# A change to a kernel

A Trainium2 kernel in Tile. Each change is traced through the code before it is run; then its result is given, and at the end why.

## The inputs

From the reference program:

~~~python
D_MODEL = 1024
BATCH = 1
SEQ = 1024
DEPTH = 1
CHUNK = 64
EPS = 1e-6
N_MOD = 6
D_HGRN = 512
D_S5 = 256
D_LRU = 256
D_MIX = D_HGRN + D_S5 + D_LRU
HGRN_HEADS = 4
HGRN_DK = D_HGRN // HGRN_HEADS
S5_GROUP = 16
S5_GROUPS = D_S5 // S5_GROUP
S5_STATE = 64
S5_DT_MIN = 0.001
S5_DT_MAX = 0.1
LRU_BLOCKS = 4
LRU_BLOCK = D_LRU // LRU_BLOCKS
CONV_W = 4
LRU_C = 8.0
PEER_HEADS = 8
N_KEYS = 128
N_EXPERTS = N_KEYS * N_KEYS
PEER_DQ = 256
PEER_TOPK = 16
PEER_BLOCK = 128
IN_COLS = 4 * D_HGRN + D_S5 + 2 * D_LRU
IN_SPLITS = (D_HGRN, 2 * D_HGRN, 3 * D_HGRN, 4 * D_HGRN, 4 * D_HGRN + D_S5, 4 * D_HGRN + D_S5 + D_LRU)
kernel_name = 'hybrid_hgrn2_s5_rglru_peer_adaln'
~~~

The reference program's inputs, by name, type and shape:

~~~text
x: float32 [1, 1024, 1024]
c: float32 [1, 1024]
w_mod: float32 [1, 1024, 6144]
b_mod: float32 [1, 6144]
g_mix: float32 [1, 1024]
w_in: float32 [1, 1024, 2816]
hgrn_lb_logits: float32 [1, 512]
s5_a_re: float32 [1, 16, 64]
s5_a_im: float32 [1, 16, 64]
s5_b_re: float32 [1, 16, 64, 16]
s5_b_im: float32 [1, 16, 64, 16]
s5_c_re: float32 [1, 16, 16, 64]
s5_c_im: float32 [1, 16, 16, 64]
s5_log_dt: float32 [1, 16]
s5_d: float32 [1, 256]
s5_w_glu: float32 [1, 256, 256]
s5_b_glu: float32 [1, 256]
lru_conv_w: float32 [1, 4, 256]
lru_conv_b: float32 [1, 256]
lru_w_a: float32 [1, 4, 64, 64]
lru_b_a: float32 [1, 256]
lru_w_x: float32 [1, 4, 64, 64]
lru_b_x: float32 [1, 256]
lru_lambda: float32 [1, 256]
g_branch: float32 [1, 1024]
w_out: float32 [1, 1024, 1024]
g_ffn: float32 [1, 1024]
peer_w_q: float32 [1, 1024, 2048]
peer_sub_keys: float32 [1, 2, 128, 128]
peer_u: float32 [1, 16384, 1024]
peer_v: float32 [1, 16384, 1024]
g_final: float32 [1024]
~~~

## The kernel

This version passes the check below. Parts that the changes do not touch are left out, as marked.

~~~python
from contextlib import ExitStack
from itertools import chain
import math
import concourse.bass as bass
import concourse.tile as tile
from concourse import mybir
from concourse._compat import with_exitstack
from concourse.masks import make_identity
F32 = mybir.dt.float32
I32 = mybir.dt.int32
U32 = mybir.dt.uint32
U8 = mybir.dt.uint8
F32R = mybir.dt.float32r
AF = mybir.ActivationFunctionType
OP = mybir.AluOpType
AX = mybir.AxisListType
SEQ = 1024
DM = 1024
KT = DM // 128
EPS = 1e-6
BLOCKS = [2, 2, 2, 2]
NTILE = SEQ // 128
DSET = [2,3,4,5]
ND = len(DSET) * 128
TBM = 256
GT = 16
GA = 8
AGB = 2
SB = 4
OB = 2
GK = 2
PS = 2
PW = 3
DEFER = ()
LM = 1
T4S = 4
S5G = ()
RTG = ()
RTS = ()
OHB = 1
GPRI = [0, 0, 500, 900]
SCP = 3
RSB = 2
PRI = 3000
UP = {}
SG = 8
SB4 = 4
WB = 8
NQ = 4
UHB = 2
UB = 3
WPB = 3
MV = (2, 0)
GT2 = 1
PORD = 1
PSTEP = 2
RF = 4
RB = 5
XO = [0, 0, 0, 0, 0]
XS = 1
XE = [0, 0, 0, 0]
PAD = 192
HRN = 2
EB = 3
PLAN = [("F", 0), ("P", 0, None), ("F", 1), ("F", 2), ("G", 4), ("P", None, 0), ("P", 1, None), ("F", 3), ("D",), ("R",), ("P", None, 1), ("P", 6, None), ("P", 7, 6), ("P", None, 7), ("E",)]
NH = 4
HP = 8
TOPK = 16
NS = HP * TOPK
NK = 128
CANDS = [(a, TOPK // (a + 1)) for a in range(TOPK)]
NCAND = sum(n for _, n in CANDS)
SEG8 = [((0, 8, 1), 0), ((8, 4, 1), 16), ((12, 2, 1), 24), ((14, 2, 1), 29), ((16, 1, 1), 33), ((17, 3, 2), 36)]
NC8 = 20
NEG = -3.0e38
COL_Q, COL_F, COL_I, COL_G, COL_U, COL_X, COL_Z = 0, 512, 1024, 1536, 2048, 2304, 2560
VECS = [("c", 8), ("b_mod", 48), ("g_mix", 8), ("g_branch", 8), ("g_ffn", 8), ("hgrn_lb_logits", 4),
        ("s5_d", 2), ("s5_b_glu", 2), ("lru_conv_b", 2), ("lru_b_a", 2), ("lru_b_x", 2),
        ("lru_lambda", 2), ("lru_conv_w", 8), ("s5_a_re", 8), ("s5_a_im", 8)]
@with_exitstack
def trunk(ctx, tc, x, c, w_mod, b_mod, g_mix, w_in, hgrn_lb_logits, s5_a_re, s5_a_im, s5_b_re, s5_b_im,
          s5_c_re, s5_c_im, s5_log_dt, s5_d, s5_w_glu, s5_b_glu, lru_conv_w, lru_conv_b,
          lru_w_a, lru_b_a, lru_w_x, lru_b_x, lru_lambda, g_branch, w_out, g_ffn,
          peer_w_q, peer_sub_keys, peer_u, peer_v, g_final, out):
    nc = tc.nc
    V, S, G, P_, D = nc.vector, nc.scalar, nc.gpsimd, nc.tensor, nc.sync
    src = {"c": c, "b_mod": b_mod, "g_mix": g_mix, "g_branch": g_branch, "g_ffn": g_ffn,
           "hgrn_lb_logits": hgrn_lb_logits, "s5_d": s5_d, "s5_b_glu": s5_b_glu, "lru_conv_b": lru_conv_b,
           "lru_b_a": lru_b_a, "lru_b_x": lru_b_x, "lru_lambda": lru_lambda, "lru_conv_w": lru_conv_w,
           "s5_a_re": s5_a_re, "s5_a_im": s5_a_im}
    x, w_mod, w_in, w_out, w_q = x[0], w_mod[0], w_in[0], w_out[0], peer_w_q[0]
    u_tab, v_tab, out = peer_u[0], peer_v[0], out[0]
    keep = ctx.enter_context(tc.tile_pool(name="keep", bufs=1))
    pk_ = ctx.enter_context(tc.tile_pool(name="pk", bufs=2))
    rp = ctx.enter_context(tc.tile_pool(name="rp", bufs=RF))
    rctx, fctx = ExitStack(), ExitStack()
    rows_, more, turn = [rp] * RF, [], [0]
    sm = rctx.enter_context(tc.tile_pool(name="sm", bufs=2))
    wp = rctx.enter_context(tc.tile_pool(name="wp", bufs=WPB))
    hp_ = rctx.enter_context(tc.tile_pool(name="hp", bufs=2))
    ps = fctx.enter_context(tc.tile_pool(name="ps", bufs=PS, space=bass.MemoryType.PSUM))
    pg_ = fctx.enter_context(tc.tile_pool(name="pg", bufs=GK, space=bass.MemoryType.PSUM))
    ph = fctx.enter_context(tc.tile_pool(name="ph", bufs=1, space=bass.MemoryType.PSUM))
    pw = fctx.enter_context(tc.tile_pool(name="pw", bufs=PW, space=bass.MemoryType.PSUM))
    const = fctx.enter_context(tc.tile_pool(name="const", bufs=1))
    pp = fctx.enter_context(tc.tile_pool(name="pp", bufs=1))
    t2 = fctx.enter_context(tc.tile_pool(name="t2", bufs=2))
    gp = fctx.enter_context(tc.tile_pool(name="gp", bufs=1))
    sfp = fctx.enter_context(tc.tile_pool(name="sf", bufs=2))
    def bank():
        return ps.tile([128, 512], F32, name="bank")
    def T4():
        return t2.tile([128, 1024], F32, name="s5", bufs=SB)
    def T2():
        return t2.tile([128, 512], F32, name="t2")
    def TS():
        return T4()[:, 0:512]
    def CS():
        return t2.tile([128, 2, TBM], F32, name="lr", bufs=4).rearrange("p a t -> p (a t)")
    def tile_n(pool, name, shape, n, **kw):
        return pool.tile([128] + shape[:-1] + [TBM], F32, name=name, **kw)[(slice(None),) * len(shape) + (slice(0, n),)]
    def mm(o, l, r, st, sp):
        P_.matmul(o, l, r, start=st, stop=sp)
    ident = keep.tile([128, 128], F32, name="ident")
    make_identity(nc, ident)
    ones = const.tile([128, 128], F32, name="ones")
    V.memset(ones, 1.0)
    epsc = keep.tile([128, 1], F32, name="epsc")
    V.memset(epsc, EPS)
    iof = keep.tile([128, 128], F32, name="iof")
    G.iota(iof, [[1, 128]], base=0, channel_multiplier=0, allow_small_or_imprecise_dtypes=True)
    rows = TS()[:, 0:128]
    V.memset(rows, 0.0)
    col = {}
    r0 = 0
    for nm, n in VECS:
        ap = src[nm]
        if nm == "lru_conv_w":
            ap = ap[0].rearrange("w (k p) -> (w k) p", p=128)
        elif nm in ("s5_a_re", "s5_a_im"):
            ap = ap[0].rearrange("(k two) s -> k (two s)", two=2)
        else:
            ap = ap.rearrange("o (k p) -> (o k) p", p=128)
        S.dma_start(out=rows[r0:r0 + n], in_=ap)
        col[nm] = r0
        r0 += n
    cols = const.tile([128, 128], F32, name="cols")
    b0 = bank()
    P_.transpose(b0[:, 0:128], rows, ident)
    V.tensor_copy(cols, b0[:, 0:128])
    def cv(nm, i=0, n=None):
        a = col[nm] + i
        return cols[:, a:a + (1 if n is None else n)]
    cond = const.tile([128, KT], F32, name="cond")
    S.activation(cond, cv("c", 0, 8), AF.Silu)
    mod = const.tile([128, 48], F32, name="mod")
    def load_w4(w, k0, c0):
        t = wp.tile([128, 4, 256], F32, name="w")
        D.dma_start(out=t, in_=w[k0 * 128:(k0 + 4) * 128, c0:c0 + 256].rearrange("(k p) n -> p k n", p=128))
        return t
    def load_w2(w, k0, c0):
        t = wp.tile([128, 2, 512], F32, name="w")
        D.dma_start(out=t, in_=w[k0 * 128:(k0 + 2) * 128, c0:c0 + 512].rearrange("(k p) n -> p k n", p=128))
        return t
    def mod_rows(a, nv):
        pm = bank()
        sv = None
        for k0 in range(0, KT, 2):
            w = load_w2(w_mod, k0, a * 128)
            for k in range(2):
                ck = cond[:, k0 + k:k0 + k + 1]
                if k0 + k < KT - nv:
                    mm(pm, ck.to_broadcast([128, 128]), w[:, k], k0 + k == 0, k0 + k == KT - 1)
                elif sv is None:
                    sv = T2()
                    V.tensor_scalar(sv, w[:, k], ck, None, op0=OP.mult)
                else:
                    V.scalar_tensor_tensor(sv, w[:, k], ck, sv, op0=OP.mult, op1=OP.add)
        if nv:
            mm(pm, ones, sv, False, True)
        return pm
    def mod_cols(a):
        pm = mod_rows(a, MV[0] if a < 16 else MV[1])
        for i in range(4):
            jk = TS()[:, 0:128]
            V.scalar_tensor_tensor(jk, pm[:, i * 128:i * 128 + 128], 1.0, ident, op0=OP.mult, op1=OP.mult,
                                   accum_out=mod[:, a + i:a + i + 1])
        V.tensor_tensor(mod[:, a:a + 4], mod[:, a:a + 4], cv("b_mod", a, 4), OP.add)
    gmod = const.tile([128, KT], F32, name="gmod")
    def load_x(t, q=D):
        xt = T4()
        q.dma_start(out=xt, in_=x[t * 128:(t + 1) * 128])
        return xt
    def rstd_rows(ss, n, p=""):
        sm_ = pk_ if p else sfp
        r = sm_.tile([128, 1], F32, name=p + "rs")
        S.activation(r, ss, AF.Sqrt, bias=epsc, scale=1.0 / n)
        r2 = sm_.tile([128, 1], F32, name=p + "rs2")
        V.reciprocal(r2, r)
        return r2
    def rstd_newton(ss, n, m=1):
        nw = pk_.tile([128, 3, 4], F32, name="nw")
        a, y, t = [nw[:, i, 0:m] for i in range(3)]
        V.tensor_scalar(a, ss, 1.0 / n, EPS, op0=OP.mult, op1=OP.add)
        V.tensor_single_scalar(t.bitcast(I32), a.bitcast(I32), 1, OP.arith_shift_right)
        V.tensor_scalar(y.bitcast(I32), t.bitcast(I32), -1.0, float(0x5F3759DF), op0=OP.mult, op1=OP.add)
        for _ in range(4):
            V.tensor_tensor(t, y, y, OP.mult)
            V.tensor_tensor(t, t, a, OP.mult)
            V.tensor_scalar(t, t, -0.5, 1.5, op0=OP.mult, op1=OP.add)
            V.tensor_tensor(y, y, t, OP.mult)
        return y
    def sumsq(xt, scr, p=""):
        ss = (pk_ if p else sfp).tile([128, 1], F32, name=p + "ss")
        S.activation(scr, xt, AF.Square, accum_out=ss)
        return ss
    lbt = const.tile([128, 4, 4], F32, name="lbt")
    lg = cv("hgrn_lb_logits", 0, 4)
    V.tensor_tensor(lbt[:, 0], lg, lg, OP.subtract)
    S.activation(lbt[:, 1], lbt[:, 0], AF.Exp)
    V.reciprocal(lbt[:, 2], lbt[:, 1])
    V.tensor_tensor(lbt[:, 3], lbt[:, 1], lbt[:, 2], OP.mult)
    lb = const.tile([128, 4], F32, name="lb")
    V.tensor_tensor(lb, lbt[:, 3], lbt[:, 3], OP.subtract)
    lb1 = const.tile([128, 4], F32, name="lb1")
    V.tensor_scalar(lb1, lb, -1.0, 1.0, op0=OP.mult, op1=OP.add)
    state = const.tile([128, NH, 128], F32, name="state")
    V.memset(state, 0.0)
    s5s = const.tile([128, 2, 8], F32, name="s5s")
    V.memset(s5s, 0.0)
    xc_tail = const.tile([128, 2, 3], F32, name="xc_tail")
    V.memset(xc_tail, 0.0)
    lru_h = const.tile([128, 2], F32, name="lru_h")
    V.memset(lru_h, 0.0)
    bcast = {}
    x1d = tc.dram_tile([SEQ, DM], F32, name="x1d")
    h2r = tc.dram_tile([SEQ, DM], F32, name="h2r")
    h2d = tc.dram_tile([128, KT, ND], F32, name="h2d")
    gd = tc.dram_tile([ND // GT, 128, NK, GT], F32, name="gd")
    gff = const.tile([128, KT], F32, name="gff")
    def bc_row(nm, a):
        t = (keep if nm == "gt2" else const).tile([128, DM], F32, name=nm)
        for half in range(2):
            hs = slice(half * 512, half * 512 + 512)
            c0 = a * 128 + half * 512
            br = T2()
            D.dma_start(out=br, in_=b_mod[:, c0:c0 + 512].to_broadcast([128, 512]))
            V.tensor_tensor(t[:, hs], mod_rows(a + 4 * half, MV[1]), br, OP.add)
            yield
        bcast[nm] = t
    def late_mod():
        yield from bc_row("gt1", 16)
        for a in (24, 28, 32, 36):
            mod_cols(a)
            yield
        V.scalar_tensor_tensor(gff, mod[:, 32:40], 1.0, cv("g_ffn", 0, 8), op0=OP.add, op1=OP.mult)
    def branch_norm(y, ks, n):
        TB = y[0].shape[-1]
        nt = TB // 128
        pb = bank()
        for i, k in enumerate(ks):
            s_ = TS()[:, 0:TB]
            S.activation(s_, y[k], AF.Square)
            for j in range(nt):
                P_.matmul(pb[:, j:j + 1], s_[:, j * 128:j * 128 + 128], ones[:, 0:1], start=i + j == 0,
                          stop=i == len(ks) - 1, skip_group_check=True)
        r = inv_rows(pb[:, 0:nt], n)
        for k in ks:
            V.scalar_tensor_tensor(y[k], y[k], cv("g_branch", k), r, op0=OP.mult, op1=OP.mult)
    def inv_rows(sums, n):
        nt = sums.shape[-1]
        rc_ = sfp.tile([128, 4], F32, name="rc")[:, 0:nt]
        S.activation(rc_, sums, AF.Sqrt, bias=epsc, scale=1.0 / n)
        V.reciprocal(rc_, rc_)
        r = bank()
        for j in range(nt):
            mm(r[:, j * 128:j * 128 + 128], rc_[:, j:j + 1].to_broadcast([128, 128]), ident, True, True)
        return r[:, 0:nt * 128]
    def norm_x(xt):
        xn = T4()
        r = rstd_rows(sumsq(xt, xn), DM)
        S.activation(xn, xt, AF.Copy, scale=r)
        return xn
    def norm_T(xn, hT, j, sc_, sh_):
        for half in range(2):
            bk = bank()
            for k in range(4):
                kk = 4 * half + k
                P_.transpose(bk[:, k * 128:k * 128 + 128], xn[:, kk * 128:kk * 128 + 128], ident)
            for k in range(4):
                kk = 4 * half + k
                S.activation(hT[:, kk, j * 128:j * 128 + 128], bk[:, k * 128:k * 128 + 128], AF.Identity,
                             bias=sh_[:, kk:kk + 1], scale=sc_[:, kk:kk + 1])
    later, side, later_done = [], [], [0]
    def front(t0, NT):
        TB = 128 * NT
# ... lines 297 to 303 left out
        def proj(c0):
            bk = bank()[:, 0:2 * TB].rearrange("p (i t) -> p i t", i=2)
            for k0 in (0, 4):
                w = load_w4(w_in, k0, c0)
                for i in range(2):
                    for k in range(4):
                        P_.matmul(bk[:, i], w[:, k, i * 128:i * 128 + 128], hT[:, k0 + k], start=k0 + i + k == 0,
                                  stop=k0 + k == KT - 1, skip_group_check=True)
            return bk
# ... lines 313 to 315 left out
        v = pp.tile([128, TBM // 128, 512], F32, name="v")
        u = tile_n(pp, "u", [2, TB], TB)
        xc = pp.tile([128, 2, TBM + 3], F32, name="xc")[:, :, 0:TB + 3]
        zg = tile_n(pp, "zg", [2, TB], TB)
        yield
        E_ = G if t0 in S5G else V
        def s5_parts():
# ... lines 323 to 334 left out
            for ri in range(2):
                pb = pw.tile([128, 512], F32, name="wq").rearrange("p (k n) -> p k n", k=8)[:, :, 0:n]
# ... lines 337 to 447 left out
        for cc in range(NT):
            sc_ = t2.tile([128, NH, 128], F32, name="scT", bufs=2)
            G.memset(sc_, 0.0)
            scT.append(sc_)
        def level(m):
# ... lines 453 to 456 left out
            for cc in range(NT):
                pk = pw.tile([128, 512], F32, name="wq")
# ... lines 459 to 466 left out
                def odd(a):
                    return a.rearrange("p (n e b) -> p n e b", e=2, b=b)[:, :, 1]
# ... lines 469 to 476 left out
        for m in range(7):
# ... lines 478 to 484 left out
            prn = sfp.tile([128, NH, TBM // (2 * bs)], F32, name=f"pr{m}", bufs=1)[:, :, 0:n]
# ... lines 486 to 549 left out
        for j in range(NT):
# ... lines 551 to 556 left out
            h2 = T4() if t0 + j + 1 < NTILE else hp_.tile([128, KT, TBM], F32, name="hT").rearrange("p k t -> p (k t)")[:, 0:DM]
# ... lines 558 to 565 left out
    def product_keys(t0, NT, h2T):
        TB = 128 * NT
        vals = [sm.tile([128, 16, TOPK], F32, name="vals", bufs=2) for _ in range(NT)]
        inds = [sm.tile([128, 16, TOPK], U32, name="inds", bufs=2) for _ in range(NT)]
        E_ = G if t0 in RTG else None if t0 in RTS else V
        rs = [(sm.tile([128, HP, TOPK], F32, name="best"), sm.tile([128, HP, TOPK], F32, name="ef")) for _ in range(NT)]
        eids = [None if t0 + j in DSET else pk_.tile([128, HP * TOPK], I32, name="eid", bufs=EB) for j in range(NT)]
        for hpi in range(2 * HP):
            if hpi % 2 == 0:
                bks = [pw.tile([128, 512], F32, name="wq") for _ in range(2)]
# ... lines 576 to 582 left out
            qT = sm.tile([128, TBM], F32, name="qT", bufs=2)[:, 0:TB]
# ... lines 584 to 587 left out
            if SCP:
                sc = sm.tile([128, TBM], F32, name="sc", bufs=SCP)[:, 0:TB]
# ... lines 590 to 608 left out
    def top16(vo, io, s_, n):
        rest = sm.tile([128, n], F32, name=f"rest{n}", bufs=RSB)
        V.max(vo[:, 0:8], s_)
        V.max_index(io[:, 0:8], vo[:, 0:8], s_)
        V.match_replace(rest, vo[:, 0:8], s_, NEG)
        V.max(vo[:, 8:16], rest)
        V.max_index(io[:, 8:16], vo[:, 8:16], rest)
    def route_part(vals, inds, E_, r, h0):
        hs, HH = slice(h0, h0 + 4), 4
        vv = vals[:, 2 * h0:2 * h0 + 8].rearrange("p (h e) k -> p h e k", e=2)
        fi = sm.tile([128, 8, TOPK], F32, name="fi", bufs=1)
# ... lines 620 to 622 left out
        cand = sm.tile([128, HH, NCAND], F32, name="cand", bufs=1)
        cidx = sm.tile([128, HH, NCAND], F32, name="cidx", bufs=2)
# ... lines 625 to 634 left out
        cid8 = sm.tile([128, HH, NC8], F32, name="cid8", bufs=2)
# ... lines 636 to 638 left out
        pos = sm.tile([128, HH, TOPK], U32, name="pos", bufs=1)
        for h in range(HH):
            top16(best[:, h0 + h], pos[:, h], cand[:, h], NCAND)
        pf = sm.tile([128, HH, TOPK], F32, name="pf", bufs=1)
        V.tensor_copy(pf, pos)
        if E_ is None:
            for h in range(HH):
                for k in range(TOPK):
                    io, ci, n = (io8, cid8, NC8) if k < 8 else (io50, cidx, NCAND)
                    jk = sm.tile([128, NCAND], F32, name="jk")
                    V.scalar_tensor_tensor(jk[:, 0:n], io, pf[:, h, k:k + 1], ci[:, h], op0=OP.is_equal, op1=OP.mult,
                                           accum_out=ef[:, h0 + h, k:k + 1])
            return
        for k0, hn, io, ci, n in ((0, 4, io8, cid8, NC8), (8, 2, io50, cidx, NCAND)):
            for h in range(0, HH, hn):
                sh = [128, hn, 8, n]
                oh = sm.tile([128, 2 * 8 * NCAND], F32, name="oh", bufs=OHB)[:, 0:hn * 8 * n]
                oh = oh.rearrange("p (h k c) -> p h k c", h=hn, k=8)
                V.tensor_tensor(oh, io.unsqueeze(1).unsqueeze(1).to_broadcast(sh),
                                pf[:, h:h + hn, k0:k0 + 8].unsqueeze(3).to_broadcast(sh), OP.is_equal)
                E_.tensor_tensor(oh, oh, ci[:, h:h + hn].unsqueeze(2).to_broadcast(sh), OP.mult)
                V.tensor_reduce(ef[:, h0 + h:h0 + h + hn, k0:k0 + 8], oh, AX.X, OP.add)
    def route(r, eid, j):
        dense = j is not None
        best, ef = r
        if dense:
            sc4 = sm.tile([128, 2 * 8 * NCAND], F32, name="oh", bufs=OHB)
            tf = sc4[:, 0:2 * NS].rearrange("p (a s) -> p a s", a=2)
            ti = sc4[:, 2 * NS:4 * NS].bitcast(I32).rearrange("p (a s) -> p a s", a=2)
            eid = sc4[:, 4 * NS:5 * NS].bitcast(I32)
            V.tensor_copy(eid, ef.rearrange("p h k -> p (h k)"))
            gate = sc4[:, 5 * NS:6 * NS].rearrange("p (h k) -> p h k", h=HP)
        else:
            gate = pk_.tile([128, HP, TOPK], F32, name="gate", bufs=EB)
        V.tensor_tensor(gate, best, best[:, :, 0:1].to_broadcast([128, HP, TOPK]), OP.subtract)
        S.activation(gate, gate, AF.Exp)
        gs = sm.tile([128, HP], F32, name="gs")
        V.tensor_reduce(gs, gate, AX.X, OP.add)
        V.reciprocal(gs, gs)
        V.tensor_tensor(gate, gate, gs.unsqueeze(2).to_broadcast([128, HP, TOPK]), OP.mult)
        if not dense:
            return eid, gate
        V.tensor_single_scalar(ti[:, 0], eid, 7, OP.arith_shift_right)
        V.tensor_single_scalar(ti[:, 1], eid, 127, OP.bitwise_and)
        V.tensor_copy(tf, ti)
        bk = ph.tile([128, 512], F32, name="rt").rearrange("p (a s) -> p a s", a=4)
        P_.transpose(bk[:, 0], tf[:, 0], ident)
        P_.transpose(bk[:, 1], tf[:, 1], ident)
        P_.transpose(bk[:, 2], gate.rearrange("p h k -> p (h k)"), ident)
        tT = gp.tile([128, 3, NS], F32, name="tT", bufs=len(DSET))
        S.copy(tT, bk[:, 0:3])
        return tT, None
    class Tok:
        pass
    def u_start(t, h2, eid, gate):
        o = Tok()
        o.t, o.h2, o.eid, o.gate = t, h2, eid, gate
        o.act = pk_.tile([128, NS], F32, name="act", bufs=3)
        if t not in DSET:
            o.h2 = pk_.tile([128, DM], F32, name="h2", bufs=1)
            S.dma_start(out=o.h2, in_=h2r[t * 128:(t + 1) * 128])
        return o
    def gates(j, tT):
        for c in range(128 // GT):
            stg = gp.tile([128, NK, GT], F32, name="stg", bufs=1)
            for q in range(GT // 4):
                pg = pg_.tile([128, 4, 128], F32, name="gk")
                oh = gp.tile([128, 2, 4, 128], F32, name="oh2", bufs=OB)
                t4 = slice(c * GT + q * 4, c * GT + q * 4 + 4)
                V.tensor_tensor(oh, iof.unsqueeze(1).unsqueeze(1).to_broadcast([128, 2, 4, 128]),
                                tT[:, 0:2, t4].unsqueeze(3).to_broadcast([128, 2, 4, 128]), OP.is_equal)
                for i in range(4):
                    t = c * GT + q * 4 + i
                    S.activation(oh[:, 0, i], oh[:, 0, i], AF.Copy, scale=tT[:, 2, t:t + 1])
                for i in range(4):
                    mm(pg[:, i], oh[:, 1, i], oh[:, 0, i], True, True)
                S.copy(stg[:, :, q * 4:q * 4 + 4].rearrange("p a t -> p t a"), pg)
            D.dma_start(out=gd[j * (128 // GT) + c], in_=stg)
    def dense():
        fctx.close()
        rctx.close()
        def pool(name, bufs=1, **kw):
            return ctx.enter_context(tc.tile_pool(name=name, bufs=bufs, **kw))
        nt = len(DSET)
        dgb = pool("dgb")
        if RB > RF:
            more.extend([pool("rq", RB - RF)] * (RB - RF))
        if PAD:
            pool("pad").tile([128, PAD], F32, name="pad")
        dv, dk, dw, dga, dh, dp = pool("dv", 2), pool("dk"), pool("dw"), pool("dga"), pool("dh"), pool("dp", 2)
        dpt, dpa, dpv = [pool(n, b, space=bass.MemoryType.PSUM) for n, b in (("dpt", 1), ("dpa", 2), ("dpv", 2))]
        acc = dk.tile([128, nt, DM], F32, name="acc")
        QW = DM // NQ
        hh = dh.tile([128, KT, ND], F32R, name="hh")
        hl = dh.tile([128, KT, ND], F32R, name="hl")
        hr = acc.rearrange("p j d -> p (j d)").rearrange("p (k t) -> p k t", k=KT)
        for k in range(KT):
            if k % HRN == 0:
                D.dma_start(out=hr[:, k:k + HRN], in_=h2d[:, k:k + HRN])
            S.copy(hh[:, k], hr[:, k])
            V.tensor_tensor(hl[:, k], hr[:, k], hh[:, k].bitcast(F32), OP.subtract)
        ws = []
        ss = dk.tile([128, nt, NQ], F32, name="ss")
        for g in range(NK):
            rs_ = slice(g * 128, g * 128 + 128)
            un = dp.tile([128, DM], F32, name="un", bufs=2)
            D.dma_start(out=un, in_=u_tab[rs_])
            if g % GA == 0:
                gt = (dga, dgb)[g // GA % 2].tile([128, ND // GT, GA, GT], F32, name="gt")
                D.dma_start(out=gt, in_=gd[:, :, g:g + GA].rearrange("c p a t -> p c a t"))
                if g + GA == NK:
                    xq = (dgb, dga)[g // GA % 2].tile([128, ND // GT, GA, GT], F32, name="gt")
                    xq = xq.rearrange("p c a t -> p (c a t)").rearrange("p (j d) -> p j d", j=nt)
                    for j, t in enumerate(DSET):
                        S.dma_start(out=xq[:, j], in_=x1d[t * 128:(t + 1) * 128])
            uh = dp.tile([128, KT, 128], F32R, name="uh", bufs=UHB)
            ul = dp.tile([128, KT, 128], F32R, name="ul", bufs=UHB)
            bk = dpt.tile([128, KT, 128], F32, name="T")
            for k in range(KT):
                P_.transpose(bk[:, k], un[:, k * 128:k * 128 + 128], ident)
            for half in range(2):
                S.copy(uh[:, 4 * half:4 * half + 4], bk[:, 4 * half:4 * half + 4])
            V.tensor_tensor(ul, bk, uh.bitcast(F32), OP.subtract)
            pA = dpa.tile([128, 512], F32, name="A")[:, 0:ND]
            for k in range(KT):
                mm(pA, uh[:, k], hh[:, k], k == 0, False)
                mm(pA, uh[:, k], hl[:, k], False, False)
            for k in range(KT):
                mm(pA, ul[:, k], hh[:, k], False, k == KT - 1)
            ag = dp.tile([128, ND], F32, name="ag", bufs=AGB)
            S.activation(ag, pA, AF.Gelu_apprx_tanh)
            if g + 1 == NK:
                S.activation(ss[:, 0, 0:1], epsc, AF.Sqrt)
                gfin = dp.tile([128, DM], F32, name="un", bufs=2)
                S.dma_start(out=gfin, in_=g_final.rearrange("(o d) -> o d", o=1).to_broadcast([128, DM]))
            agv = ag.rearrange("p (c t) -> p c t", t=GT)
            V.tensor_tensor(agv, agv, gt[:, :, g % GA], OP.mult)
            w = dw.tile([128, 2, ND], F32R, name="w", bufs=WB)
            S.copy(w[:, 0], ag)
            V.tensor_tensor(w[:, 1], ag, w[:, 0].bitcast(F32), OP.subtract)
            ws.append(w)
            if g + 4 == NK:
                for j in range(nt):
                    V.tensor_tensor(acc[:, j], acc[:, j], bcast["gt2"], OP.mult)
                    V.tensor_tensor(acc[:, j], acc[:, j], xq[:, j], OP.add)
            if len(ws) < SG:
                continue
            g0 = g + 1 - SG
            for qd in range(NQ):
                qs = slice(qd * QW, qd * QW + QW)
                pv = dpv.tile([128, nt, QW], F32, name="V")
                for e0 in range(0, SG, SB4):
                    vn = dv.tile([128, SB4, QW], F32, name="vn", bufs=UB)
                    r0 = (g0 + e0) * 128
                    D.dma_start(out=vn, in_=v_tab[r0:r0 + SB4 * 128, qs].rearrange("(e p) d -> p e d", p=128))
                    vh = dv.tile([128, SB4, QW], F32R, name="vh")
                    S.copy(vh, vn)
                    vl = dv.tile([128, SB4, QW], F32R, name="vl")
                    V.tensor_tensor(vl, vn, vh.bitcast(F32), OP.subtract)
                    for j in range(nt):
                        js = slice(j * 128, j * 128 + 128)
                        for e in range(SB4):
                            w = ws[e0 + e]
                            first, last = e0 + e == 0, e0 + e == SG - 1
                            for i, (l, r) in enumerate(((w[:, 0, js], vh), (w[:, 1, js], vh), (w[:, 0, js], vl))):
                                P_.matmul(pv[:, j], l, r[:, e], start=first and i == 0 and j % 2 == 0, stop=last and i == 2,
                                          skip_group_check=True)
                a = acc[:, :, qs]
                if g0 == 0:
                    V.tensor_copy(a, pv)
                    continue
                if g + 1 < NK:
                    V.tensor_tensor(a, a, pv, OP.add)
                    continue
                for j0 in range(0, nt, 2):
                    a, p2 = acc[:, j0:j0 + 2, qs], pv[:, j0:j0 + 2]
                    V.tensor_tensor(p2, p2, bcast["gt2"][:, qs].unsqueeze(1).to_broadcast([128, 2, QW]), OP.mult)
                    V.tensor_tensor(a, a, p2, OP.add)
                    for j in range(j0, j0 + 2):
                        jk = dp.tile([128, ND], F32, name="ag", bufs=AGB)[:, 0:QW]
                        S.activation(jk, acc[:, j, qs], AF.Square, accum_out=ss[:, j, qd:qd + 1])
                    V.tensor_tensor(a, a, gfin[:, qs].unsqueeze(1).to_broadcast([128, 2, QW]), OP.mult)
            ws = []
        dense.end = acc, ss
    def dense_end():
        acc, ss = dense.end
        st = pk_.tile([128, 4], F32, name="st")
        V.tensor_reduce(st, ss, AX.X, OP.add)
        r = pk_.tile([128, 4], F32, name="st")
        S.activation(r, st, AF.Sqrt, bias=epsc, scale=1.0 / DM)
        V.reciprocal(r, r)
        for j, t in enumerate(DSET):
            if j % 2:
                S.activation(acc[:, j], acc[:, j], AF.Copy, scale=r[:, j:j + 1])
            else:
                V.tensor_scalar(acc[:, j], acc[:, j], r[:, j:j + 1], None, op0=OP.mult)
            (S if j % 2 else D).dma_start(out=out[t * 128:(t + 1) * 128], in_=acc[:, j])
    def row():
        turn[0] += 1
        return rows_[turn[0] % len(rows_)].tile([128, DM], F32, name="row")
    def u_slot(o, k):
        ur = row()
        G.indirect_dma_start(out=ur, out_offset=None, in_=u_tab,
                             in_offset=bass.IndirectOffsetOnAxis(ap=o.eid[:, k:k + 1], axis=0))
        if o.t in UP and k % UP[o.t] == 1:
            G.tensor_tensor(ur, ur, o.h2, OP.mult)
            S.activation(ur, ur, AF.Copy, accum_out=o.act[:, k:k + 1])
        else:
            V.scalar_tensor_tensor(ur, ur, 1.0, o.h2, op0=OP.mult, op1=OP.mult, accum_out=o.act[:, k:k + 1])
    def v_start(o):
        o.wgt = pk_.tile([128, NS], F32, name="wgt")
        S.activation(o.wgt, o.act, AF.Gelu_apprx_tanh)
        V.tensor_tensor(o.wgt, o.wgt, o.gate.rearrange("p h k -> p (h k)"), OP.mult)
        o.fin = pk_.tile([128, DM], F32, name="fin", bufs=1)
    def v_slot(o, k):
        vr = row()
        G.indirect_dma_start(out=vr, out_offset=None, in_=v_tab,
                             in_offset=bass.IndirectOffsetOnAxis(ap=o.eid[:, k:k + 1], axis=0))
        if k == 0:
            V.tensor_scalar(o.fin, vr, o.wgt[:, k:k + 1], None, op0=OP.mult)
        else:
            V.scalar_tensor_tensor(o.fin, vr, o.wgt[:, k:k + 1], o.fin, op0=OP.mult, op1=OP.add)
    def v_end(o):
        t, tmp = o.t, o.fin
        V.tensor_tensor(tmp, tmp, bcast["gt2"], OP.mult)
        finish(t, tmp, row)
    def finish(t, tmp, row):
        xt, gfin = row(), row()
        S.dma_start(out=gfin, in_=g_final.rearrange("(o d) -> o d", o=1).to_broadcast([128, DM]))
        S.dma_start(out=xt, in_=x1d[t * 128:(t + 1) * 128])
        V.tensor_tensor(tmp, tmp, xt, OP.add)
        r = rstd_newton(sumsq(tmp, xt, "f"), DM)
        V.scalar_tensor_tensor(tmp, tmp, r, gfin, op0=OP.mult, op1=OP.mult)
        S.dma_start(out=out[t * 128:(t + 1) * 128], in_=tmp)
    blocks, t0 = [], 0
    for n in BLOCKS:
        blocks.append((t0, n))
        t0 += n
    toks = {}
    def drain(side):
        for g in side:
            for _ in g:
                pass
        side.clear()
    def run_front(b):
        t0, n = blocks[b]
        if b == 0:
            side.append(late_mod())
        for h2T in ahead.pop():
            pass
        drain(side)
        if b + 1 < len(blocks):
            ahead.append(front(*blocks[b + 1]))
        steps = 0
        for i, _ in enumerate(product_keys(t0, n, h2T)):
            while ahead and i >= XO[b] and steps < min(XE[b], (i + 1 - XO[b]) * XS):
                next(ahead[0])
                steps += 1
        if b == GT2:
            for _ in bc_row("gt2", 40):
                pass
    def phase(tu, tv, k0=0, k1=NS):
        at = tc.cur_priority
        tc.cur_priority = at + PRI
        slots(tu, tv, k0, k1)
        tc.cur_priority = at + (tc.cur_priority - at - PRI)
    def slots(tu, tv, k0, k1):
        o = v = None
        if tu is not None:
            o = toks[tu] = u_start(*toks[tu])
        if tv is not None:
            v = toks[tv]
            if k0 == 0:
                v_start(v)
        for k in range(k0, k1):
            if o is not None:
                u_slot(o, k)
            if v is not None:
                v_slot(v, k)
        if v is not None and k1 == NS:
            v_end(v)
    head = front(*blocks[0])
    ahead = [head]
    next(head)
    for a in (0, 4, 8, 12):
        mod_cols(a)
    V.scalar_tensor_tensor(gmod, mod[:, 8:16], 1.0, cv("g_mix", 0, 8), op0=OP.add, op1=OP.mult)
    next(head)
    it_ = CS()[:, 0:128].bitcast(I32)
    G.iota(it_, [[1, 128]], base=0, channel_multiplier=0)
    is_ = CS()[:, 0:128].bitcast(I32)
    G.iota(is_, [[0, 128]], base=0, channel_multiplier=1)
    xr_ = CS()[:, 0:128].bitcast(I32)
    V.tensor_tensor(xr_, it_, is_, OP.bitwise_xor)
    sf = CS()[:, 0:128]
    V.tensor_tensor(sf, it_, is_, OP.is_ge)
    xf = CS()[:, 0:128]
    V.tensor_copy(xf, xr_)
    xm = CS()[:, 0:128]
    V.scalar_tensor_tensor(xm, xf, 1.0, sf, op0=OP.add, op1=OP.mult)
    masks = const.tile([128, 8, 128], U8, name="masks")
    lo, hi = CS()[:, 0:128], None
    V.tensor_single_scalar(masks[:, 0], xm, 1.0, OP.is_equal)
    for m in range(7):
        b = 1 << m
        V.tensor_single_scalar(lo, xm, float(b + 1), OP.is_ge)
        V.scalar_tensor_tensor(masks[:, m + 1], xm, float(2 * b + 1), lo, op0=OP.is_lt, op1=OP.mult)
    bd = const.tile([128, 4, 128], F32, name="bd")
    V.memset(bd, 0.0)
    for q in range(2):
        for e in range(2):
            S.dma_start(out=bd[64 * e:64 * e + 64, q, 64 * e:64 * e + 64], in_=lru_w_a[0, 2 * q + e])
            S.dma_start(out=bd[64 * e:64 * e + 64, 2 + q, 64 * e:64 * e + 64], in_=lru_w_x[0, 2 * q + e])
    sp = const.tile([128, 8, 2], F32, name="sp")
    lam = cv("lru_lambda", 0, 2)
    S.activation(sp[:, 0], lam, AF.Abs)
    S.activation(sp[:, 1], sp[:, 0], AF.Exp, scale=-1.0)
    V.tensor_scalar(sp[:, 2], sp[:, 1], 1.0, None, op0=OP.add)
    S.activation(sp[:, 3], sp[:, 2], AF.Ln)
    V.tensor_scalar(sp[:, 4], sp[:, 2], -1.0, 1e-30, op0=OP.add, op1=OP.max)
    V.reciprocal(sp[:, 5], sp[:, 4])
    V.tensor_tensor(sp[:, 5], sp[:, 5], sp[:, 3], OP.mult)
    V.tensor_tensor(sp[:, 5], sp[:, 5], sp[:, 1], OP.mult)
    V.tensor_single_scalar(sp[:, 6], sp[:, 2], 1.0, OP.is_equal)
    V.tensor_tensor(sp[:, 6], sp[:, 6], sp[:, 1], OP.mult)
    V.tensor_tensor(sp[:, 5], sp[:, 5], sp[:, 6], OP.add)
    V.tensor_scalar(sp[:, 7], lam, -1.0, 0.0, op0=OP.mult, op1=OP.max)
    V.tensor_tensor(sp[:, 7], sp[:, 7], sp[:, 5], OP.add)
    spp = const.tile([128, 2], F32, name="spp")
    spn = const.tile([128, 2], F32, name="spn")
    V.tensor_scalar(spp, sp[:, 7], 8.0, None, op0=OP.mult)
    V.tensor_scalar(spn, sp[:, 7], -8.0, None, op0=OP.mult)
    CW = [6.28125, 0.0019350051879882812, 3.0199159819567e-07]
    MAGIC = 12582912.0
    PI = 3.1415925
    def reduce_angle(a, n, tmp):
        V.tensor_scalar(tmp, a, 1.0 / (2.0 * math.pi), MAGIC, op0=OP.mult, op1=OP.add)
        V.tensor_scalar(tmp, tmp, MAGIC, None, op0=OP.subtract)
        for k in CW:
            V.scalar_tensor_tensor(a, tmp, -k, a, op0=OP.mult, op1=OP.add)
        V.tensor_scalar(a, a, PI, -PI, op0=OP.min, op1=OP.max)
    halfpi = const.tile([128, 1], F32, name="halfpi")
    V.memset(halfpi, math.pi / 2)
    def sincos(s_out, c_out, a, tmp):
        S.activation(s_out, a, AF.Sin)
        S.activation(tmp, a, AF.Abs)
        S.activation(c_out, tmp, AF.Sin, bias=halfpi, scale=-1.0)
    ld = const.tile([8, 2], F32, name="ld")
    S.dma_start(out=ld, in_=s5_log_dt.rearrange("o (k two) -> (o k) two", two=2))
    ldx = CS()[0:8, 0:128].rearrange("p (a b) -> p a b", a=2)
    V.tensor_copy(ldx, ld.unsqueeze(2).to_broadcast([8, 2, 64]))
    b1 = pg_.tile([128, 4, 128], F32, name="gk").rearrange("p a s -> p (a s)")
    P_.transpose(b1[:, 0:8], ldx.rearrange("k a b -> k (a b)"), ident[0:8, 0:8])
    z5 = const.tile([128, 16, 8], F32, name="z5")
    dtc, lre, lim, mag, th, sn, cs, tq, abr, abi, den, nr, zr_, zi_, ta, tb_ = [z5[:, i] for i in range(16)]
    S.activation(dtc, b1[:, 0:8], AF.Exp)
    V.tensor_single_scalar(lre, cv("s5_a_re", 0, 8), -1e-4, OP.min)
    V.tensor_copy(lim, cv("s5_a_im", 0, 8))
    V.tensor_tensor(mag, lre, dtc, OP.mult)
    S.activation(mag, mag, AF.Exp)
    V.tensor_tensor(th, lim, dtc, OP.mult)
    reduce_angle(th, 8, tq)
    sincos(sn, cs, th, tq)
    V.tensor_tensor(abr, mag, cs, OP.mult)
    V.tensor_tensor(abi, mag, sn, OP.mult)
    V.tensor_tensor(den, lre, lre, OP.mult)
    V.tensor_tensor(ta, lim, lim, OP.mult)
    V.tensor_tensor(den, den, ta, OP.add)
    V.reciprocal(den, den)
    V.tensor_scalar(nr, abr, 1.0, None, op0=OP.subtract)
    V.tensor_tensor(zr_, nr, lre, OP.mult)
    V.tensor_tensor(ta, abi, lim, OP.mult)
    V.tensor_tensor(zr_, zr_, ta, OP.add)
    V.tensor_tensor(zr_, zr_, den, OP.mult)
    V.tensor_tensor(zi_, abi, lre, OP.mult)
    V.tensor_tensor(ta, nr, lim, OP.mult)
    V.tensor_tensor(zi_, zi_, ta, OP.subtract)
    V.tensor_tensor(zi_, zi_, den, OP.mult)
    pwr = const.tile([128, T4S + 1, 2, 8], F32, name="pwr")
    V.memset(pwr[:, 0, 0], 1.0)
    V.memset(pwr[:, 0, 1], 0.0)
    V.tensor_copy(pwr[:, 1, 0], abr)
    V.tensor_copy(pwr[:, 1, 1], abi)
    for e in range(2, T4S + 1):
        pr_, pi_ = pwr[:, e - 1, 0], pwr[:, e - 1, 1]
        V.tensor_tensor(ta, pr_, abr, OP.mult)
        V.tensor_tensor(tb_, pi_, abi, OP.mult)
        V.tensor_tensor(pwr[:, e, 0], ta, tb_, OP.subtract)
        V.tensor_tensor(ta, pr_, abi, OP.mult)
        V.tensor_tensor(tb_, pi_, abr, OP.mult)
        V.tensor_tensor(pwr[:, e, 1], ta, tb_, OP.add)
    mT = const.tile([128, 8], F32, name="mT")
    thT = const.tile([128, 8], F32, name="thT")
    V.tensor_tensor(ta, lre, dtc, OP.mult)
    S.activation(mT, ta, AF.Exp, scale=float(T4S))
    V.tensor_scalar(thT, th, float(T4S), None, op0=OP.mult)
    bw = CS()[:, 0:512].rearrange("p (i k c) -> p i k c", i=4, c=16)
    bre, bim, zbr, zbi = bw[:, 0], bw[:, 1], bw[:, 2], bw[:, 3]
    for t, a in ((bre, s5_b_re), (bim, s5_b_im)):
        S.dma_start(out=t, in_=a[0].rearrange("(k two) s c -> (two s) k c", two=2))
    tm = CS()[:, 0:256].rearrange("p (i k c) -> p i k c", i=2, c=16)
    def cmul(o_re, o_im, a_re, a_im, f_re, f_im, t_):
        V.tensor_tensor(t_, a_im, f_im, OP.mult)
        V.tensor_tensor(o_re, a_re, f_re, OP.mult)
        V.tensor_tensor(o_re, o_re, t_, OP.subtract)
        V.tensor_tensor(t_, a_im, f_re, OP.mult)
        V.tensor_tensor(o_im, a_re, f_im, OP.mult)
        V.tensor_tensor(o_im, o_im, t_, OP.add)
    def c16(a):
        return a.unsqueeze(2).to_broadcast([128, 8, 16])
    cmul(zbr, zbi, bre, bim, c16(zr_), c16(zi_), tm[:, 0])
    par = const.tile([128, 2], F32, name="par")
# ... lines 1051 to 1057 left out
    for ri, a in ((0, s5_c_re), (1, s5_c_im)):
# ... lines 1059 to 1063 left out
        bb = pg_.tile([128, 4, 128], F32, name="gk").rearrange("p a s -> p (a s)")
# ... lines 1065 to 1067 left out
    bP = const.tile([128, 2, 8, 128], F32, name="bP")
    cP = const.tile([128, 2, 8, 128], F32, name="cP")
    toep = const.tile([128, 8, 128], F32, name="toep")
# ... lines 1071 to 1081 left out
    for ri in range(2):
        for k0 in (0, 4):
            bb = pg_.tile([128, 4, 128], F32, name="gk")
# ... lines 1085 to 1099 left out
    for k in range(8):
        bb = pg_.tile([128, 4, 128], F32, name="gk")[:, 0]
# ... lines 1102 to 1110 left out
    bb = pg_.tile([128, 4, 128], F32, name="gk")[:, 0]
    P_.transpose(bb[:, 0:8], drx.rearrange("k j c -> k (j c)"), ident[0:8, 0:8])
    dcol = const.tile([128, 8], F32, name="dcol")
# ... lines 1114 to 1116 left out
    NST = TBM // T4S
    dec = const.tile([128, 8, NST], F32, name="dec")
# ... lines 1119 to 1121 left out
    G.iota(tau, [[1, NST]], base=1, channel_multiplier=0, allow_small_or_imprecise_dtypes=True)
    rotc = const.tile([128, 8, NST], F32, name="rotc")
    rots = const.tile([128, 8, NST], F32, name="rots")
# ... lines 1125 to 1130 left out
    wglu = const.tile([128, 2, 256], F32, name="wglu")
    S.dma_start(out=wglu, in_=s5_w_glu[0].rearrange("(k p) n -> p k n", p=128))
    skT = sm.tile([128, 2, 128], F32, name="skT", bufs=1)
    sk = CS()[:, 0:256].rearrange("p (a d) -> p a d", a=2)
    S.dma_start(out=sk, in_=peer_sub_keys[0].rearrange("a k d -> k a d"))
    bb = pg_.tile([128, 4, 128], F32, name="gk").rearrange("p a s -> p (a s)")
# ... lines 1137 to 1139 left out
    io8 = sm.tile([128, NC8], F32, name="io8", bufs=1)
    for (o, n, d), p0 in SEG8:
        G.iota(io8[:, o:o + n], [[d, n]], base=p0, channel_multiplier=0, allow_small_or_imprecise_dtypes=True)
    io50 = sm.tile([128, NCAND], F32, name="io50", bufs=1)
    G.iota(io50, [[1, NCAND]], base=0, channel_multiplier=0, allow_small_or_imprecise_dtypes=True)
    next(head)
    for step in PLAN:
        if step[0] == "F":
            run_front(step[1])
# ... lines 1149 to 1163 left out
_INS = ['x', 'c', 'w_mod', 'b_mod', 'g_mix', 'w_in', 'hgrn_lb_logits', 's5_a_re', 's5_a_im', 's5_b_re', 's5_b_im',
# ... lines 1165 to 1167 left out
_OUTS = [((1, 1024, 1024), 'float32')]
def kernel(**inputs):
# ... lines 1170 to 1176 left out
    for name in _INS:
        a = _np.ascontiguousarray(inputs[name])
        arrays[f"in_{name}_dram"] = a
        args.append(nc.dram_tensor(f"in_{name}_dram", a.shape, _mybir.dt.from_np(a.dtype), kind="ExternalInput").ap())
    for i, (shape, dtype) in enumerate(_OUTS):
        dt = _mybir.dt.from_np(_np.dtype(dtype))
        args.append(nc.dram_tensor(f"out_{i}_dram", shape, dt, kind="ExternalOutput").ap())
# ... lines 1184 to 1189 left out
~~~

## The check

Each version is built for the chip and then run in the instruction-level simulator with its race detector on. The run must end, and the outputs must be finite and agree with the reference within bounds. A version can fail by a data race, a semaphore race, a deadlock, NaN or inf, wrong values, a read of memory that it has not written, or a refusal by the build. The simulator fills memory that was never written with NaN and refuses most reads of bytes that still belong to an earlier tile. Tile gives a tile its slot at its first write; tiles of one tag take their slots in the order in which the code first writes them, while other ready work may be reordered; a deadlock over slots is found when the kernel is built.

## Change 1, to the kernel above

~~~diff
--- before.py
+++ after.py
@@ -62,11 +62,11 @@
 PAD = 192
 HRN = 2
 EB = 3
-PLAN = [("F", 0), ("P", 0, None), ("F", 1), ("F", 2), ("G", 4), ("P", None, 0), ("P", 1, None), ("F", 3), ("D",), ("R",), ("P", None, 1), ("P", 6, None), ("P", 7, 6), ("P", None, 7), ("E",)]
 NH = 4
 HP = 8
 TOPK = 16
 NS = HP * TOPK
+PLAN = [("F", 0), ("P", 0, None), ("F", 1), ("F", 2), ("G", 4), ("P", None, 0, 0, 64), ("P", 1, None), ("F", 3), ("D",), ("R",), ("P", None, 0, 64, NS), ("P", None, 1), ("P", 6, None), ("P", 7, 6), ("P", None, 7), ("E",)]
 NK = 128
 CANDS = [(a, TOPK // (a + 1)) for a in range(TOPK)]
 NCAND = sum(n for _, n in CANDS)
~~~

### Trace

1. The diff, hunk by hunk.
   - The old `PLAN` line goes. It ran tile 0's V phase whole, as `("P", None, 0)`, before `("P", 1, None)` and `("F", 3)`.
   - The new `PLAN` stands below `NS`. It has `("P", None, 0, 0, 64)` in the old place and `("P", None, 0, 64, NS)` after `("D",)` and `("R",)`.
   - No shape or bank changes. The lifetimes of tile 0's `eid`, `wgt` and `fin` grow (pool `pk_`), and 64 `row` gathers move behind the dense section.

2. Is `NS` defined when `PLAN` is built? `NS = HP * TOPK` = 128 is on the line above it. Closed.

3. Do the halves cover k once? `def phase(tu, tv, k0=0, k1=NS)` passes both bounds to `slots`. The dispatch of "P" is in the left-out lines 1149-1163, so how five entries reach `phase` is not visible. With both bounds passed, the first half does k = 0..63, with `v_start` under `if k0 == 0`. The second does k = 64..127, with `v_end` under `k1 == NS`. At k = 64 the `else` branch of `v_slot` accumulates into the existing `o.fin`. `toks[0]` is the Tok stored by `u_start`. The values stay right.

4. `fin` has `bufs=1`. Is it taken twice? Tile 0's is held across F3 and D. The next `v_start` is tile 1's, coded after the second half, so its first write follows tile 0's `v_end`. Closed for `fin`. `wgt` has the pool's 2 slots: tile 0 holds one, tile 1 takes the other, and tile 6 comes after tile 0 has ended. Closed.

5. `act` has `bufs=3`, with tiles 0, 1, 6, 7. Tile 0's is last read by `S.activation(o.wgt, o.act, AF.Gelu_apprx_tanh)` in the first half, so tile 7 can take its slot. `gate` has `bufs=EB` = 3, and tile 0's is last read in the same `v_start`. Both close.

6. `eid` has `bufs=EB` = 3 as well. `None if t0 + j in DSET` excludes tiles 2..5, so four tiles take slots: 0 and 1 in F0, 6 and 7 in F3. Slots: 0 → a, 1 → b, 6 → c, 7 → must wait for a. Who holds a? `ap=o.eid[:, k:k + 1]` in `v_slot`, up to k = 127. Previously k = 127 was coded before F3. Now k = 64..127 are coded after F3, D and R. Tile 7's `eid`, whose writing line in `product_keys` is left out, therefore waits for gathers later in the code.

7. Can those gathers simply be moved ahead? Each needs a `row`. Until D all rows come from `rp` with RF = 4, and pulling `rp` rows forward needs nothing of F3. D, however, does `more.extend([pool("rq", RB - RF)] * (RB - RF))` with RB = 5, adding one row in a new pool. The R step's lines are left out; `more` has no other visible use, so R is taken to add it to `rows_`. `rows_[turn[0] % len(rows_)]` then sends every fifth gather to `rq`. Since `v_slot` chains through `o.fin`, the second half cannot finish without those rows.

8. When may `rq` be written? `dense()` starts with `fctx.close()` and `rctx.close()`; `dgb` (32·8·16·4 = 16384 bytes) and then `rq` (4096 bytes) are opened after `rp`, over the space that `sm` and its successors had. That space is free only when F3's users of it are finished. `sm` holds `vals`, `inds`, `best` and `ef` of tiles 6 and 7, and `ef` is the float form of the ids that become `eid`. Tile 7's `ef` stays live until its `eid` is written.

9. The circle: tile 7's `eid` waits for slot a; slot a waits for gather k = 127 of tile 0; that chain passes through an `rq` row; `rq` waits for the closed pools; `sm` waits for tile 7's routing, including the read of `ef`. Does it need the whole pool to be waited for, or just overlapping bytes? `rq` starts 16 KiB above `dgb`'s base, which may fall on `oh` or `pos` rather than on `ef`. Byte-wise waiting could then leave the circle open. The printed lines do not settle it.

10. Remaining places. `bcast["gt2"]` is made in F2, before tile 0's `v_end`, in `keep`. `x1d` rows of tile 0 are written in F0. `h2` with `bufs=1` is used by U phases only; tile 6 follows tile 1 as before. Indirect gathers stay on GpSimd, a legal issuer. No race appears.

11. Weighing: values, bounds and operands hold. The riskiest point is the fourth `eid` over three slots, whose release now lies behind the pool switch. EB = 3 exactly fitted tiles 1, 6 and 7; tile 0 now makes a fourth. The forecast is a slot cycle found at build; the chance of a pass is that `rq`'s bytes come free without tile 7's `eid`.

Verdict before the run: it deadlocks (chance of passing: 22 in 100).

### Result

The version deadlocked.

~~~text
DeadlockException: Deadlock detected!
Tile eid_10010 (needed by I-10382, InstTensorCopy from kernel.py::599) is waiting for a slot of tag 'eid' (without tag= or offset=, a tile's tag is its name) of pool 'pk' (bufs=3); all of that tag's slots are held by eid_10009, eid_1760, eid_1761.
Tile h2_25666 (needed by I-25667, InstDMACopy from kernel.py::699) is waiting for a slot of tag 'h2' (without tag= or offset=, a tile's tag is its name) of pool 'pk' (bufs=1); all of that tag's slots are held by h2_25023.
Tile gt_14116 (needed by I-14117, InstDMACopy from kernel.py::748) is waiting for a slot of tag 'gt' (without tag= or offset=, a tile's tag is its name) of pool 'dga' (bufs=1); all of that tag's slots are held by gt_12480.
Tile row_24043 (needed by I-24046, InstDMACopy from kernel.py::855) is waiting for a slot of tag 'row' (without tag= or offset=, a tile's tag is its name) of pool 'rp' (bufs=4); all of that tag's slots are held by row_24018, row_24023, row_24028, row_24033.
Tile ag_11797 (needed by I-11798, InstActivation from kernel.py::769) is waiting for a slot of tag 'ag' (without tag= or offset=, a tile's tag is its name) of pool 'dp' (bufs=2); all of that tag's slots are held by ag_11703, ag_11750.
Tile A_11866 (needed by I-11867, InstMatmult from kernel.py::123) is waiting for a slot of tag 'A' (without tag= or offset=, a tile's tag is its name) of pool 'dpa' (bufs=2); all of that tag's slots are held by A_11772, A_11819.
Tile T_11995 (needed by I-11996, InstMatmult from kernel.py::758) is waiting for a slot of tag 'T' (without tag= or offset=, a tile's tag is its name) of pool 'dpt' (bufs=1); all of that tag's slots are held by T_11948.
Tile uh_11946 (needed by I-11957, InstTensorCopy from kernel.py::760) is waiting for a slot of tag 'uh' (without tag= or offset=, a tile's tag is its name) of pool 'dp' (bufs=2); all of that tag's slots are held by uh_11852, uh_11899.
[cut]
~~~

## Trying a fix

Steps 6 to 9 found it: eid_10010 is tile 7's, and eid_1760, eid_1761 and eid_10009 are those of tiles 0, 1 and 6. Four lifetimes overlap, so `eid` needs four slots. `act` can give up one to pay for it. The message is cut.

~~~diff
--- before.py
+++ after.py
@@ -570,5 +570,5 @@
         E_ = G if t0 in RTG else None if t0 in RTS else V
         rs = [(sm.tile([128, HP, TOPK], F32, name="best"), sm.tile([128, HP, TOPK], F32, name="ef")) for _ in range(NT)]
-        eids = [None if t0 + j in DSET else pk_.tile([128, HP * TOPK], I32, name="eid", bufs=EB) for j in range(NT)]
+        eids = [None if t0 + j in DSET else pk_.tile([128, HP * TOPK], I32, name="eid", bufs=EB + 1) for j in range(NT)]
         for hpi in range(2 * HP):
             if hpi % 2 == 0:
@@ -694,5 +694,5 @@
         o = Tok()
         o.t, o.h2, o.eid, o.gate = t, h2, eid, gate
-        o.act = pk_.tile([128, NS], F32, name="act", bufs=3)
+        o.act = pk_.tile([128, NS], F32, name="act", bufs=2)
         if t not in DSET:
             o.h2 = pk_.tile([128, DM], F32, name="h2", bufs=1)
~~~

Tile 7's `eid` no longer waits for tile 0's gathers, so its routing can finish and free the closed pools. Pool `pk_` keeps its size: `eid` gains 512 bytes per partition and `act` gives up 512. With two `act` slots, tile 6 follows the `v_start` of tile 0 and tile 7 that of tile 1, both coded earlier. The left-out "P" dispatch and a cycle hidden in the cut message remain risks, both judged small. Chance of passing: 88 in 100.

The patched version passed the check.

The pass confirms that a fourth `eid` slot lifts the deadlock; the patched version was not run on a chip. It cures the fault and keeps tile 0's split V phase. It gives up the third `act` slot, so tile 6's first `act` write waits for tile 0's `v_start`. No run tested that hunk alone, so its need is not proven. A separate `bufs=1` tile for tile 0's remaining ids could serve instead.

## Why change 1 failed

A tag needs as many slots as it has tiles alive at once, when a later tile must be written before an earlier one can be released. The slot rule comes from the message, the check's text and the code. In the kernel before the change, tile 0's last gather was coded before `("F", 3)` and needed nothing from it, so its slot could come free for tile 7. After the change the later gathers of tile 0 still read its `eid`, and every fifth of them is taken to need a row of `rq`, whose space lies over that of the closed pools and waits for tile 7's routing. This second half of the circle is inferred: the lines of the R step and the byte layout are not printed. The message shows only that a gather of `v_slot` waits for a row.

On a chip. The build stops while the instructions are being ordered, so no program exists and nothing reaches a chip.

The trace in hindsight. Steps 6 to 9 decided it. Step 10 is false where it says "`bcast["gt2"]` is made in F2": `if b == GT2` with `GT2 = 1` makes it in F1. That does no harm, as it is still before tile 0's `v_end`.

The doubt of step 9, whether byte-wise waiting leaves the circle open, is settled as a result: the build did stop, and with a fourth `eid` slot the patched version passed. Which `sm` bytes lie under `rq` remains unprinted. Step 3 rested on the left-out dispatch of "P", step 7 on the left-out R lines, and step 10's `x1d` remark on left-out lines of `front`.

To carry over. When part of a phase is moved behind later allocations of a tag it still reads, recount the live tiles of that tag against its `bufs`, and check whether the moved part needs space that opens only after the waiting tile is done.
